# A change to a kernel

A Trainium2 kernel in Tile. Each change is traced through the code before it is run; then its result is given, and at the end why.

## The inputs

From the reference program:

~~~python
D_MODEL = 1024
BATCH = 1
SEQ = 256
DEPTH = 2
CHUNK = 64
N_A_LAYERS = max(1, DEPTH // 2)
N_B_LAYERS = DEPTH - N_A_LAYERS
GLA_HEADS = 4
GLA_DK = D_MODEL // 2 // GLA_HEADS
GLA_DV = D_MODEL // GLA_HEADS
GLA_GATE_RANK = 16
GLA_GATE_TAU = 16.0
GLA_HK = GLA_HEADS * GLA_DK
GLA_HV = GLA_HEADS * GLA_DV
GLA_IN = 2 * GLA_HK + 2 * GLA_HV + GLA_GATE_RANK
DIFF_HEADS = 8
DIFF_DH = D_MODEL // (2 * DIFF_HEADS)
DIFF_DV = 2 * DIFF_DH
DIFF_QK = DIFF_HEADS * DIFF_DH
Q_BLOCK = 128
REL_BUCKETS = 32
REL_MAX_DIST = 128
MOE_GROUPS = 4
MOE_EXPERTS_PER_GROUP = 4
MOE_EXPERTS = MOE_GROUPS * MOE_EXPERTS_PER_GROUP
MOE_TOPK = 2
MOE_FF = D_MODEL // 2
DEEPNORM_ALPHA = (2.0 * DEPTH) ** 0.25
DEEPNORM_BETA = (8.0 * DEPTH) ** -0.25
LN_EPS = 1e-5
NEG_INF = -1e30
D_CONV = 256
CONV_GROUPS = 4
CONV_WIDTH = 3
D_GMLP = 256
GMLP_HEADS = 4
GMLP_HEAD_DIM = D_GMLP // GMLP_HEADS
GMLP_CHUNK = 128
HEAD_DIM = 64
NSA_HEADS = 8
NSA_KV_HEADS = 2
NSA_GROUP = NSA_HEADS // NSA_KV_HEADS
def setup_inputs(seed=0):
    out = dict(first_inputs(seed))
    for name, value in second_inputs(seed + 1).items():
        if name != "x":
            out[name + "_2"] = value
    return out
def setup_inputs(seed=0):
    import zlib
    import numpy as np
    out = dict(_drawn_inputs(seed))
    spreads = {}
    factors = {'b_lam_k1': 8.0, 'b_lam_q2': 8.0, 'b_g_sub': 3.939, 'ck_b1_2': 2.935}
    for name, (base, spread) in spreads.items():
        noise = np.random.default_rng([zlib.crc32(name.encode()), seed]).standard_normal(out[name].shape)
        drawn = base * np.exp(spread * noise) if base else spread * noise
        out[name] = jnp.asarray(drawn.astype(out[name].dtype))
    for name, factor in factors.items():
        out[name] = (out[name] * factor).astype(out[name].dtype)
    return out
~~~

## The kernel

This version passes the check below. Parts that the changes do not touch are left out, as marked.

~~~python
import math
from contextlib import ExitStack
import concourse.bass as bass
import concourse.tile as tile
from concourse import mybir
from concourse.masks import make_identity
from concourse._compat import with_exitstack
F32 = mybir.dt.float32
F32R = mybir.dt.float32r
I32 = mybir.dt.int32
AF = mybir.ActivationFunctionType
ALU = mybir.AluOpType
AX = mybir.AxisListType.X
PSUM = bass.MemoryType.PSUM
DRAM = bass.MemoryType.DRAM
P = 128
T = 256
D = 1024
NK = D // P
# ... lines 20 to 23 left out
UNIT = 2048
# ... lines 25 to 36 left out
def block_kernel(ctx: ExitStack, tc: tile.TileContext, A: dict, out: bass.AP, stop=None, cap=CAP):
    nc = tc.nc
    V, S, G, PE = nc.vector, nc.scalar, nc.gpsimd, nc.tensor
    def pool(stack, **kw):
        return stack.enter_context(tc.tile_pool(**kw))
    def phase_pool(stack, name, bufs=1):
        return pool(stack, name=name, bufs=bufs, reuse_waits="tile")
    const = pool(ctx, name="const", bufs=1)
    stream = pool(ctx, name="stream", bufs=1)
    base = pool(ctx, name="base", bufs=1)
    tiny = pool(ctx, name="tiny", bufs=2)
    psum = pool(ctx, name="psum", bufs=2, space=PSUM)
    dram = pool(ctx, name="dram", bufs=1, space=DRAM)
    uid = [0]
    def nm(s):
        uid[0] += 1
        return f"{s}_{uid[0]}"
    def ps(tag):
        return psum.tile([P, 512], F32, tag=tag, name=nm(tag), bufs=4 if tag == "acc" else 2)
    next_unit = [0]
    behind = []
    def unit():
        u = next_unit[0]
        next_unit[0] += 1
        if u == 0:
            r = first
        else:
            r = stream.tile([P, UNIT], F32, tag="raw", name=f"raw{u}", bufs=RAW)
            nc.sync.dma_start(r, A["wts"][u])
        hi = stream.tile([P, UNIT], F32R, tag="hi", name=f"hi{u}", bufs=HL)
        lo = stream.tile([P, UNIT], F32R, tag="lo", name=f"lo{u}", bufs=HL)
        with ExitStack() as st:
            for ins in behind:
                st.enter_context(tc.issue_after(ins.ins))
            for c in range(2):
                s = slice(c * UNIT // 2, (c + 1) * UNIT // 2)
                split(hi[:, s], lo[:, s], r[:, s])
        return hi, lo
    def mm3(o, lh, ll, rh, rl, start, stop):
        PE.matmul(o, lh, rh, start=start, stop=False)
        PE.matmul(o, lh, rl, start=False, stop=False)
        PE.matmul(o, ll, rh, start=False, stop=stop)
    def split(hi, lo, src):
        return [S.copy(hi, src), V.tensor_tensor(lo, src, hi, op=ALU.subtract)]
    def row_bcast(eng, dst, src, offset, n):
        eng.dma_start(dst, bass.AP(tensor=src.tensor, offset=src.offset + offset, ap=[[0, dst.shape[0]], [1, n]]))
    x32 = base.tile([P, NK, T], F32, tag="x32", name="x32_0")
    first = stream.tile([P, UNIT], F32, tag="raw", name="raw0", bufs=RAW)
    for q in range(2):
        nc.sync.dma_start(x32[:, q * 4:q * 4 + 4, :], A["xT"][:, q * 4:q * 4 + 4, :])
        nc.sync.dma_start(first[:, q * 1024:q * 1024 + 1024], A["wts"][0][:, q * 1024:q * 1024 + 1024])
    ident = const.tile([P, P], F32, name="ident")
    make_identity(nc, ident)
    io = const.tile([P, P], F32, name="io")
    G.iota(io, pattern=[[1, P]], base=1, channel_multiplier=0, allow_small_or_imprecise_dtypes=True)
    jp = const.tile([P, P], F32, name="jp")
    G.iota(jp, pattern=[[1, P]], base=0, channel_multiplier=-1, allow_small_or_imprecise_dtypes=True)
    mhalf = const.tile([P, 8], F32, name="mhalf")
    G.memset(mhalf, -0.5)
    rev = const.tile([P, 4], F32, name="rev")
    for i in range(4):
        G.memset(rev[:, i:i + 1], 4.0 - i)
    upper = const.tile([P, P], F32, name="upper")
    V.tensor_scalar(upper, jp, 0.0, None, op0=ALU.is_gt)
    ones = const.tile([P, P], F32, name="ones")
    G.memset(ones, 1.0)
    lower64 = const.tile([P, P], F32, name="lower64")
    V.tensor_scalar(lower64, jp, 0.0, None, op0=ALU.is_lt)
# ... lines 105 to 110 left out
    V.tensor_scalar(mask_ge, jp, 0.0, None, op0=ALU.is_ge)
# ... lines 112 to 115 left out
    for qb in range(2):
        G.iota(cmp_end[:, qb], pattern=[[16, 15]], base=31 - qb * P, channel_multiplier=-1,
               allow_small_or_imprecise_dtypes=True)
    cmp_neg = const.tile([P, 2, 15], F32, name="cmp_neg")
    V.tensor_scalar(cmp_neg, cmp_end, 0.0, NEG, op0=ALU.is_gt, op1=ALU.mult)
    cmp_01 = const.tile([P, 2, 15], F32, name="cmp_01")
    V.tensor_scalar(cmp_01, cmp_end, 0.0, None, op0=ALU.is_le)
    base_e = const.tile([P, 4], F32, name="base_e")
    G.memset(base_e, math.e)
    def load_router(layer):
        rw = const.tile([P, NK, 20], F32, tag="route_w", name=nm("route_w"))
        rb = const.tile([P, 20], F32, tag="route_b", name=nm("route_b"))
        tc.keep_in_program_order(S.dma_start(rw, A["route_w"][layer]))
        row_bcast(S, rb, A["route_b"], layer * 20, 20)
        return rw, rb
    def rsqrt(dst, var, n):
        t = tiny.tile([P, 4], F32, tag="rs", name=nm("rs"), bufs=4)
        V.tensor_scalar(t[:, :n], var, EPS, None, op0=ALU.add)
        G.tensor_tensor(dst, t[:, :n], mhalf[:, :n], op=ALU.pow)
    ax = base.tile([P, 2, D], F32, name="ax")
    def new_pair():
        return (base.tile([P, NK, T], F32R, tag="xh", name=nm("xh")),
                base.tile([P, NK, T], F32R, tag="xl", name=nm("xl")))
    ln_idx = [0]
    def load_gb():
        i = ln_idx[0]
        ln_idx[0] += 1
        gb = base.tile([P, 2, D], F32, tag="gb", name=nm("gb"))
        row_bcast(S, gb.rearrange("p a b -> p (a b)"), A["lnp"], i * 2 * D, 2 * D)
        return gb
# ... lines 146 to 152 stand in the diff
            r = ax[:, tb, :]
            if self.accs is not None:
                for h in range(2):
                    sl = slice(h * 512, (h + 1) * 512)
                    V.scalar_tensor_tensor(r[:, sl], self.accs[tb][h], self.scale, r[:, sl],
                                           op0=ALU.mult, op1=ALU.add)
            st = tiny.tile([P, 2, 6], F32, tag="bst", name=nm("bst"))
            mv = tiny.tile([P, 2], F32, tag="mv", name=nm("mv"))
            rs = tiny.tile([P, 1], F32, tag="rstd", name=nm("rstd"))
            for h in range(2):
                V.bn_stats(st[:, h, :], r[:, h * 512:(h + 1) * 512])
            V.bn_aggr(mv, st.rearrange("p a b -> p (a b)"))
            rsqrt(rs, mv[:, 1:2], 1)
# ... lines 166 to 172 stand in the diff
                pt = ps("acc")
                for i in range(4):
                    k = q * 4 + i
                    PE.transpose(pt[:, i * P:(i + 1) * P], r[:, k * P:(k + 1) * P], ident)
                last = put((slice(None), slice(q * 4, q * 4 + 4), slice(tb * P, tb * P + P)),
                    pt.rearrange("p (a b) -> p a b", a=4))
            return last
    def ln_to_T(ln):
        pair = new_pair()
        def step(tb):
            r = ln.rows(tb)
            with tc.high_priority():
                behind[:] = ln.transposed(tb, r, lambda sl, p: split(pair[0][sl], pair[1][sl], p))
            S.mul(r, r, ALPHA)
        return pair, step
    def check_stop(name):
        if stop == name:
            for tb in range(2):
                nc.sync.dma_start(out[0, tb * P:(tb + 1) * P, :], ax[:, tb, :])
            raise Stop()
    def mm_B(o, x, u, cb, tb=None):
        wh, wl = u
        ts_ = slice(0, T) if tb is None else slice(tb * P, tb * P + P)
        for k in range(NK):
            s = slice(k * 256 + cb * P, k * 256 + cb * P + P)
            mm3(o[:, ts_], wh[:, s], wl[:, s], x[0][:, k, ts_], x[1][:, k, ts_], k == 0, k == NK - 1)
    def mm_A(o, x, u, tb, half=None):
        wh, wl = u
        ts_ = slice(tb * P, tb * P + P)
        n = 256 if half is None else 512
        for kk in range(UNIT // n):
            k = kk + (4 * half if half else 0)
            s = slice(kk * n, kk * n + n)
            mm3(o[:, :n], x[0][:, k, ts_], x[1][:, k, ts_], wh[:, s], wl[:, s], k == 0, k == NK - 1)
    def out_proj(y, us, tb, accs):
        ts_ = slice(tb * P, tb * P + P)
        for n, (wh, wl) in enumerate(us):
            for kb in range(2):
                k = n * 2 + kb
                for h in range(2):
                    s = slice(kb * 1024 + h * 512, kb * 1024 + h * 512 + 512)
                    mm3(accs[h], y[0][:, k, ts_], y[1][:, k, ts_], wh[:, s], wl[:, s], k == 0, k == NK - 1)
    def rows_to_T(r, y, tb, k0, nk, tags):
        for q in range(0, nk, 4):
# ... lines 217 to 220 left out
            sl = (slice(None), slice(k0 + q, k0 + q + n), slice(tb * P, tb * P + P))
            split(y[0][sl], y[1][sl], pt[:, :n * P].rearrange("p (a b) -> p a b", a=n))
    def gla():
        with ExitStack() as st:
            c = phase_pool(st, "gla")
            w = phase_pool(st, "glaw", 2)
            x = new_pair()
            for q in range(4):
                sl = (slice(None), slice(q * 2, q * 2 + 2), slice(None))
                split(x[0][sl], x[1][sl], x32[sl])
# ... lines 231 to 239 left out
            pk = [ps("acc"), ps("acc")]
# ... lines 241 to 243 left out
            pl = ps("ma")
            for k in range(NK):
                PE.matmul(pl[:16, :T], wlr[:, k, :], x32[:, k, :], start=k == 0, stop=k == NK - 1)
            S.copy(lrT[0:16, :], pl[:16, :T])
            v = c.tile([P, 2, D], F32, name="v")
            def values(h):
                us = [unit(), unit()]
                po = [ps("ma"), ps("mb")]
# ... lines 252 to 258 left out
            y = c.tile([P, 2, D], F32, name="y")
            zs = y[:, 0, :].rearrange("p (a b) -> p a b", a=2)
            t = y[:, 1, :].rearrange("p (a b) -> p a b", a=2)
            for tb in range(2):
                z = ps("acc")
# ... lines 264 to 271 left out
            for tb in range(2):
                after = ps("acc")
# ... lines 274 to 277 left out
            pd = ps("acc")
# ... lines 279 to 286 left out
            for i in range(2):
                u = unit()
                for cb in range(2):
                    o = ps(("ma", "mb")[cb])
# ... lines 291 to 293 left out
            tc.keep_in_program_order(S.dma_start(ax, A["x"].rearrange("o (t p) d -> p (o t) d", p=P)))
            for tb in range(2):
                S.mul(ax[:, tb, :], ax[:, tb, :], ALPHA)
            gn = c.tile([P, D], F32, name="gn")
            row_bcast(S, gn, A["a_g_norm"], 0, D)
            gb = load_gb()
            sg = c.tile([P, 2, D], F32, name="sg")
# ... lines 301 to 303 left out
            def norm(tb):
                ss = tiny.tile([P, 4], F32, tag="ss", name=nm("ss"))
                rs = tiny.tile([P, 4], F32, tag="rs4", name=nm("rs4"))
                for h in range(4):
                    sl = slice((h % 2) * 256, (h % 2) * 256 + 256)
                    scr = w.tile([P, 256], F32, tag="scr", name=nm("scr"))
                    S.activation(scr, po[tb][h // 2][:, sl], AF.Square, scale=1.0 / 16.0, accum_out=ss[:, h:h + 1])
                rsqrt(rs, ss, 4)
                V.tensor_tensor(sg[:, tb, :], sg[:, tb, :], gn, op=ALU.mult)
                for h in range(4):
                    sl = slice((h % 2) * 256, (h % 2) * 256 + 256)
                    V.scalar_tensor_tensor(y[:, tb, h * 256:(h + 1) * 256], po[tb][h // 2][:, sl], rs[:, h:h + 1],
                                           sg[:, tb, h * 256:(h + 1) * 256], op0=ALU.mult, op1=ALU.mult)
            for ch in range(4):
                tb, half = divmod(ch, 2)
                pt = slice(half * 64, half * 64 + 64)
                if half == 0:
                    po[tb] = [ps("acc"), ps("acc")]
                cur = w.tile([P, 4, 256], F32, tag="state", name=nm("state"))
                for hp in range(2):
                    pkv = ps(("ma", "mb")[hp])
# ... lines 325 to 330 left out
                    else:
                        for i in range(2):
                            h = hp * 2 + i
                            V.scalar_tensor_tensor(cur[:, h, :], prev[:, h, :], dec[:, h, ch:ch + 1],
                                                   pkv[:, i * 256:(i + 1) * 256], op0=ALU.mult, op1=ALU.add)
                o = ps("acc")
# ... lines 337 to 341 left out
                              qT[:, h, ch * 64:(ch + 1) * 64], cur[:, h, :], start=True, stop=True)
                prev = cur
                if half == 1:
                    norm(tb)
            yT = new_pair()
            us = [unit() for _ in range(4)]
            accs = []
            for tb in range(2):
                rows_to_T(y[:, tb, :], yT, tb, 0, NK, ("ma", "mb"))
                accs.append([ps("acc"), ps("acc")])
                out_proj(yT, us, tb, accs[tb])
            return LN(gb, accs), scratch, router
    def moe(layer, ln, wr, rb):
        XX = new_pair()
        xT = base.tile([P, NK, T], F32, tag="x32", name=nm("x32"))
        Xr = [[t[:, tb * 4:(tb + 1) * 4, :].rearrange("p a b -> p (a b)") for tb in range(2)] for t in XX]
        with ExitStack() as st:
            c = phase_pool(st, f"moe{layer}")
            w = phase_pool(st, f"moew{layer}", 2)
            sel_iota = io
            if cap != P:
                sel_iota = c.tile([P, P], F32, name="sel_iota")
                V.tensor_copy(sel_iota, io)
                V.memset(sel_iota[:, cap:], -1.0)
            oh = c.tile([P, 2, 4], F32, name="oh")
# ... lines 367 to 372 stand in the diff
                V.tensor_tensor(eq, eq, rev, op=ALU.mult)
                V.reduce_max(m, eq, axis=AX)
                V.tensor_scalar(eq, eq, m, None, op0=ALU.is_equal)
            routed = {}
            def route(tb):
                pl = ps("ma")
                for k in range(NK):
                    PE.matmul(pl[:, :20], xT[:, k, tb * P:(tb + 1) * P], wr[:, k, :], start=k == 0, stop=k == NK - 1)
                lg = c.tile([P, 20], F32, name=nm("lg"))
                V.tensor_tensor(lg, pl[:, :20], rb, op=ALU.add)
                gmax = c.tile([P, 1], F32, name=nm("gmax"))
                V.reduce_max(gmax, lg[:, 0:4], axis=AX)
                first_max(oh[:, tb, :], lg[:, 0:4], gmax)
                pp = ps("mb")
                for t in range(tb + 1):
                    PE.matmul(pp[:, 0:4], upper if t == tb else ones, oh[:, t, :], start=t == 0, stop=t == tb)
                V.scalar_tensor_tensor(posp[:, tb, :], pp[:, 0:4], 1.0, oh[:, tb, :], op0=ALU.add, op1=ALU.mult)
                routed[tb] = (lg, gmax)
            def slots(tb, g):
                return V.tensor_scalar(Pm[:, tb, g, :], sel_iota, posp[:, tb, g:g + 1], None, op0=ALU.is_equal)
            def weigh(tb):
                lg, gmax = routed[tb]
                def t4(s):
                    return c.tile([P, 4], F32, name=nm(s))
                def t1(s):
                    return c.tile([P, 1], F32, name=nm(s))
                o = oh[:, tb, :]
                ge, gs, es, pr, tmp = t4("ge"), t1("gs"), t4("es"), t4("pr"), c.tile([P, 4, 4], F32, name=nm("tmp"))
                V.tensor_scalar(ge, lg[:, 0:4], gmax, None, op0=ALU.subtract)
                V.tensor_tensor(tmp, lg[:, 4:20].rearrange("p (g e) -> p g e", g=4),
                                o[:, :, None].to_broadcast([P, 4, 4]), op=ALU.mult)
                V.reduce_sum(es, tmp.rearrange("p g e -> p e g"), axis=AX)
                emax, ss = t1("emax"), t1("es_s")
                V.reduce_max(emax, es, axis=AX)
                V.tensor_scalar(pr, es, emax, None, op0=ALU.subtract)
                for a, t in ((ge, gs), (pr, ss)):
                    G.tensor_tensor(a, base_e, a, op=ALU.pow)
                    V.reduce_sum(t, a, axis=AX)
                    V.reciprocal(t, t)
                V.tensor_scalar(pr, pr, ss, None, op0=ALU.mult)
                m1, m2, oh1, oh2, pr2 = t1("m1"), t1("m2"), t4("oh1"), t4("oh2"), t4("pr2")
                V.reduce_max(m1, pr, axis=AX)
                first_max(oh1, pr, m1)
                V.scalar_tensor_tensor(pr2, oh1, -2.0, pr, op0=ALU.mult, op1=ALU.add)
                V.reduce_max(m2, pr2, axis=AX)
                first_max(oh2, pr2, m2)
                V.tensor_tensor(oh1, oh1, oh2, op=ALU.add)
                V.tensor_tensor(m1, m1, m2, op=ALU.add)
                V.reciprocal(m1, m1)
                V.tensor_tensor(gs, gs, m1, op=ALU.mult)
                V.tensor_tensor(pr, pr, oh1, op=ALU.mult)
# ... lines 424 to 448 stand in the diff
                                PE.matmul(p[:, j * P:(j + 1) * P], Xr[i][tb][:, k * P:(k + 1) * P], Pg(tb),
                                          start=tb == 0, stop=tb == 1)
                        dst = res[i][:, q * 4:q * 4 + 4, :].rearrange("p a b -> p (a b)")
                        if i == 0:
                            S.copy(dst, p)
# ... lines 454 to 471 stand in the diff
                    PE.transpose(p[:, i * P:(i + 1) * P], h[:, i * P:(i + 1) * P], ident)
                return hidden_parts(p)
# ... lines 474 to 481 stand in the diff
                    ycur[0] = [ps("acc"), ps("acc")]
                for n in range(2):
                    dh, dl = unit()
                    for fb in range(2):
                        f = n * 2 + fb
                        for half in range(2):
# ... lines 488 to 495 stand in the diff
                    wh, wl = us[half] if us else unit()
                    for kk in range(4):
                        k = half * 4 + kk
                        s = slice(kk * 512, kk * 512 + 512)
                        mm3(o, xg[0][:, k, :], xg[1][:, k, :], wh[:, s], wl[:, s], k == 0, k == NK - 1)
                return o
            def prepare(g):
                Pg = lambda tb: Pm[:, tb, g, :]
                if g:
                    for tb in range(2):
                        slots(tb, g)
                return gather(Pg), Pg
            u0 = [unit(), unit()]
            for tb in range(2):
                with tc.high_priority():
                    r = ln.rows(tb)
                    act = ln.transposed(tb, r, lambda sl, p: S.copy(xT[sl], p))
                    route(tb)
                    behind[:] = [act, slots(tb, 0)]
                split(Xr[0][tb], Xr[1][tb], r)
            gb = load_gb()
            nxt = prepare(0)
            pend = None
            for e in range(16):
                g = e // 4
                if e % 4 == 0:
                    xg, Pg = nxt
                pg_ = GU(xg, "ma", None if e else u0)
                if e == 0:
# ... lines 525 to 530 stand in the diff
                if pend:
                    hT = hidden_T(pend[1])
                sgt = w.tile([P, 512], F32, tag="sg", name=nm("sg"))
                S.activation(sgt, pg_, AF.Silu)
                pu_ = GU(xg, "mb")
                h = w.tile([P, 512], F32, tag="h", name=nm("h"))
                V.scalar_tensor_tensor(h, sgt, cs[:, e % 4:e % 4 + 1], pu_, op0=ALU.mult, op1=ALU.mult)
                if pend:
                    down(pend[0], *hT, pend[2])
# ... lines 540 to 554 stand in the diff
                    Pf = c.tile([P, 2, P], F32R, tag="Pf", name=nm("Pf"))
                    io2 = w.tile([P, P], F32, tag="h", name=nm("io2"))
                    V.tensor_scalar(io2, io, float(cap), None, op0=ALU.add)
# ... lines 558 to 566 stand in the diff
                    for e in range(g * 4, g * 4 + 4):
                        gu = []
                        for which in range(2):
                            o = ps(("ma", "mb")[which])
                            src = (A["moe_w_gate"], A["moe_w_up"])[which]
                            for k in range(NK):
                                wt = c.tile([P, D], F32, tag="wt", name=nm("wt"))
                                nc.sync.dma_start(wt[:, :512], src[layer, e, k * P:(k + 1) * P, :])
                                PE.matmul(o, x32g[:, k, :], wt[:, :512], start=k == 0, stop=k == NK - 1)
                            gu.append(o)
                        sgt = w.tile([P, 512], F32, tag="sg", name=nm("sg"))
                        S.activation(sgt, gu[0], AF.Silu)
                        h = w.tile([P, 512], F32, tag="h", name=nm("h"))
                        V.scalar_tensor_tensor(h, sgt, cs[:, e % 4:e % 4 + 1], gu[1], op0=ALU.mult, op1=ALU.mult)
                        p = ps("ma")
                        for i in range(4):
                            PE.transpose(p[:, i * P:(i + 1) * P], h[:, i * P:(i + 1) * P], ident)
                        hT = w.tile([P, 4, P], F32, tag="sg", name=nm("hTf"))
                        V.tensor_copy(hT.rearrange("p a b -> p (a b)"), p)
                        for f in range(4):
                            wt = c.tile([P, D], F32, tag="wt", name=nm("wt"))
                            nc.sync.dma_start(wt, A["moe_w_down"][layer, e, f * P:(f + 1) * P, :])
# ... lines 589 to 596 stand in the diff
        tab, oneh = c[:, 0:8], c[:, 512:896]
        tabb = c[:, 1024:2048].rearrange("p (h q) -> p h q", h=8)
        tc.keep_in_program_order(S.dma_start(tab, A["rel_table"]))
        S.dma_start(oneh, A["buckets"])
        V.tensor_copy(tabb, tab[:, :, None].to_broadcast([32, 8, P]))
        for half in range(2):
            rr = base.tile([P, 4, 384], F32, tag="x32", name=nm("rr"))
            for i in range(4):
                p = ps(("ma", "mb")[i % 2])
                PE.matmul(p[:, :384], tabb[:, half * 4 + i, :], oneh, start=True, stop=True)
                S.copy(rr[:, i, :], p[:, :384])
            S.dma_start(scratch[:, half * 4:half * 4 + 4, :], rr)
        return scratch
    def diff(scratch, ln):
        x, ln_step = ln_to_T(ln)
        with ExitStack() as st:
            c = phase_pool(st, "diff")
            w = phase_pool(st, "diffw", 2)
            Tb = c.tile([P, 8, 256], F32, name="Tb")
            S.dma_start(Tb, bass.AP(tensor=scratch.tensor, offset=scratch.offset + 127,
                                    ap=[[8 * 384 - 1, P], [384, 8], [1, 256]]))
            V.memset(Tb[0:64, :, 192:256], NEG)
            lm = c.tile([P, 4, 64], F32, name="lm")
            for i, n in enumerate(("b_lam_q1", "b_lam_k1", "b_lam_q2", "b_lam_k2")):
                row_bcast(S, lm[:, i, :], A[n], 0, 64)
# ... lines 622 to 629 left out
            V.tensor_scalar(lam, lam, LAMBDA_INIT, None, op0=ALU.add)
# ... lines 631 to 635 left out
            v = c.tile([P, 2, D], F32, name="v")
            def proj_v(h, lead=None):
                us = [unit(), unit()]
                for tb in range(2):
                    if lead:
                        lead(tb)
                    o = ps("acc")
# ... lines 643 to 646 left out
            def proj_qk(i, j, cb, u):
                o = ps("acc")
# ... lines 649 to 655 left out
            def scores(h, qb):
                blk, off = divmod(h, 2)
                hs = slice(off * 64, off * 64 + 64)
# ... lines 659 to 663 left out
                p = ps("ma")
# ... lines 665 to 667 left out
                for i in range(2):
                    V.scalar_tensor_tensor(pr[:, i, :nk], p[:, i * 256:i * 256 + nk], 0.125, bias,
                                           op0=ALU.mult, op1=ALU.add)
                V.reduce_max(mx, pr[:, :, :nk], axis=AX)
# ... lines 672 to 681 left out
            def weights_T(h, qb):
                pr = prs.pop((h, qb))
                pt = ps("mb")
# ... lines 685 to 693 left out
            def fill_v(tb):
                if tb == 0:
                    held["v"] = [unit(), unit()]
                o = ps("acc")
# ... lines 698 to 702 left out
            gb = load_gb()
# ... lines 704 to 714 left out
            accs = []
            for qb in range(2):
                pos_ = [ps("ma"), ps("mb")]
# ... lines 718 to 721 left out
                for hq in range(2):
                    ss = tiny.tile([P, 4], F32, tag="ss", name=nm("ss"))
                    rs = tiny.tile([P, 4], F32, tag="rs4", name=nm("rs4"))
# ... lines 725 to 728 left out
                    rsqrt(rs, ss, 4)
                    for i in range(4):
                        h = hq * 4 + i
                        V.scalar_tensor_tensor(y[:, qb, h * P:(h + 1) * P], pos_[hq][:, i * P:(i + 1) * P],
                                               rs[:, i:i + 1], gsub, op0=ALU.mult, op1=ALU.mult)
                rows_to_T(y[:, qb, :], yT, qb, 0, NK, ("acc",))
                accs.append([ps("acc"), ps("acc")])
                out_proj(yT, us, qb, accs[qb])
            return LN(gb, accs), router
    def ffn(ln):
        x, ln_step = ln_to_T(ln)
        with ExitStack() as st:
            w = phase_pool(st, "ffn", 2)
            nf = 2 * FF_PAIRS
            def h_pair(f):
                return (w.tile([P, T], F32R, tag="hh", name=nm("hh"), bufs=4),
                        w.tile([P, T], F32R, tag="hl", name=nm("hl"), bufs=4))
            def down(f, hT, dw, tb):
                fb = f % 2
                for h in range(2):
                    s = slice(fb * 1024 + h * 512, fb * 1024 + h * 512 + 512)
                    mm3(accs[tb][h], hT[0][:, tb * P:(tb + 1) * P], hT[1][:, tb * P:(tb + 1) * P],
                        dw[0][:, s], dw[1][:, s], f == 0, f == nf - 1)
            def rows_gu(ug, uu, tb):
                pg, pu = ps("ma"), ps("mb")
# ... lines 754 to 760 left out
            def rows_T(h, hTs, tb, tag):
                pt = ps(tag)
                ts_ = slice(tb * P, tb * P + P)
                for fb in range(2):
                    PE.transpose(pt[:, fb * P:(fb + 1) * P], h[:, fb * P:(fb + 1) * P], ident)
                for fb in range(2):
                    split(hTs[fb][0][:, ts_], hTs[fb][1][:, ts_], pt[:, fb * P:(fb + 1) * P])
            ug, uu = unit(), unit()
            hs = []
            for tb in range(2):
                ln_step(tb)
                hs.append(rows_gu(ug, uu, tb))
            gb = load_gb()
            accs = [[ps("acc") for _ in range(2)] for _ in range(2)]
            hTs = [h_pair(0), h_pair(1)]
            dw = unit()
            for tb in range(2):
                rows_T(hs[tb], hTs, tb, ("ma", "mb")[tb])
            todo = [(fb, hTs[fb], dw) for fb in range(2)]
            for pair in range(1, FF_PAIRS - 1):
                ug, uu = unit(), unit()
                dw = None
                for fb in range(2):
                    f = pair * 2 + fb
                    pg, pu = ps("ma"), ps("mb")
# ... lines 786 to 791 left out
                    hT = h_pair(f)
                    split(hT[0], hT[1], h)
                    if dw is None:
                        dw = unit()
                    todo.append((f, hT, dw))
                    while len(todo) > 1:
                        a = todo.pop(0)
                        for tb in range(2):
                            down(*a, tb)
# ... lines 801 to 804 left out
            for tb in range(2):
                h = rows_gu(ug, uu, tb)
                while todo:
                    a = todo.pop(0)
                    for t in range(2):
                        down(*a, t)
                rows_T(h, hTs, tb, ("ma", "mb")[tb])
                for fb in range(2):
                    down(f + fb, hTs[fb], dw, tb)
            return LN(gb, accs, 0.5)
    def mixer(l, ln):
        x, ln_step = ln_to_T(ln)
        with ExitStack() as st:
            c = phase_pool(st, f"mix{l}")
            w = phase_pool(st, f"mixw{l}", 2)
            w1 = []
            for i in range(2):
                w1.append(base.tile([P, 16, P], F32, tag=("x32", "gb")[i], name=nm("w1")))
# ... lines 823 to 832 left out
            split(glw[0][:, :, 0:24], glw[1][:, :, 0:24], wgl)
# ... lines 834 to 845 left out
            for tb in range(2):
                ln_step(tb)
                o = ps("ma")
                mm_A(o, x, uv, tb)
                S.copy(vv[:, tb, :], o[:, :256])
                o = ps("mb")
# ... lines 852 to 856 left out
            for i in range(2):
                o = ps(("ma", "mb")[i])
# ... lines 859 to 867 left out
                kxs.append(kx)
# ... lines 869 to 871 left out
            for i in range(2):
                o = ps("acc")
                mm_B(o, x, uu, i)
                S.activation(uT[:, i, :], o[:, :T], AF.Gelu_apprx_tanh)
                p = ps("acc")
# ... lines 877 to 879 left out
                V.tensor_tensor(b1, p[:, 30:31], pcol[:, 32 + i:33 + i], op=ALU.add)
                hci = c.tile([P, 30], F32, name=f"hc{i}")
                S.activation(hci, p[:, :30], AF.Gelu_apprx_tanh, bias=b1)
                hc.append(hci)
            gt = c.tile([P, 2, 8, 3], F32, name="gt")
            p = ps("acc")
# ... lines 886 to 889 left out
            p = ps("acc")
            for tb in range(2):
                PE.transpose(p[:, tb * 32:(tb + 1) * 32], gT[:, tb * P:(tb + 1) * P], ident[0:32, 0:32])
            V.tensor_scalar(gt.rearrange("p t h b -> p t (h b)"),
                            p[:, :64].rearrange("p (t e) -> p t e", t=2)[:, :, 0:24], 0.5, 0.5,
                            op0=ALU.mult, op1=ALU.add)
            for tb in range(2):
                bst = tiny.tile([P, 6], F32, tag="bst1", name=nm("bst1"))
                mv = tiny.tile([P, 2], F32, tag="mv", name=nm("mv"))
                rs = tiny.tile([P, 1], F32, tag="rstd", name=nm("rstd"))
                V.bn_stats(bst, vg[:, tb, :])
                V.bn_aggr(mv, bst)
                rsqrt(rs, mv[:, 1:2], 1)
                V.scalar_tensor_tensor(vg[:, tb, :], vg[:, tb, :], mv[:, 0:1], gmb[:, 0, :],
                                       op0=ALU.subtract, op1=ALU.mult)
                V.scalar_tensor_tensor(vg[:, tb, :], vg[:, tb, :], rs, gmb[:, 1, :], op0=ALU.mult, op1=ALU.add)
            kT = c.tile([P, 2, T], F32, name="kT")
            u = unit()
            for cb in range(2):
                o = ps("acc")
# ... lines 910 to 912 left out
            p = ps("ma")
# ... lines 914 to 918 left out
            p = ps("mb")
# ... lines 920 to 926 left out
            for i in range(2):
                u = unit()
                for cb in range(2):
                    o = ps("acc")
# ... lines 931 to 935 left out
            def fill_conv(i, cb):
                if cb == 0:
                    held["u"] = unit()
                o = ps("acc")
# ... lines 940 to 942 left out
            def fill_gmlp():
                for hp in range(2):
                    p = ps("acc")
# ... lines 946 to 950 left out
                    V.tensor_tensor(yb[:, hp, :].rearrange("p (c q) -> p c q", c=2),
                                    p[:, :T].rearrange("p (c q) -> p c q", c=2),
                                    bsb[:, hp, None, :].to_broadcast([P, 2, P]), op=ALU.add)
# ... lines 954 to 957 left out
            def cmp_scores(qb):
# ... lines 959 to 961 left out
                for g in range(2):
                    pc = ps("ma")
                    for r in range(4):
                        PE.matmul(pc[:, r * 15:r * 15 + 15], qT[g * 64:(g + 1) * 64, r, qb * P:(qb + 1) * P],
                                  kcT[g * 64:(g + 1) * 64, :], start=True, stop=True)
                    V.scalar_tensor_tensor(sc[:, g * 4:g * 4 + 4, :],
                                           pc[:, :60].rearrange("p (a b) -> p a b", a=4), 0.125,
                                           cmp_neg[:, qb, None, :].to_broadcast([P, 4, 15]),
                                           op0=ALU.mult, op1=ALU.add)
                m8 = tiny.tile([P, 8], F32, tag="m8", name=nm("m8"))
                V.reduce_max(m8, sc, axis=AX)
# ... lines 973 to 975 left out
                V.reduce_sum(s8, sc, axis=AX)
# ... lines 977 to 981 left out
            def cmp_T(cp):
                pt = ps("mb")
# ... lines 984 to 993 left out
            def scores(n):
# ... lines 995 to 1001 left out
                p = ps("ma")
# ... lines 1003 to 1005 left out
                V.scalar_tensor_tensor(pr3, p.rearrange("p (a b) -> p a b", a=per), 0.125,
                                       mask_causal[:, None, 256 - nk:].to_broadcast([P, per, nk]),
                                       op0=ALU.mult, op1=ALU.add)
                V.reduce_max(mx[:, :per], pr3, axis=AX)
# ... lines 1010 to 1017 left out
            def weights_T(n):
                pr = prs.pop(n)
                pt = ps("mb")
# ... lines 1021 to 1026 left out
            def values(n):
# ... lines 1028 to 1030 left out
                if qb not in oacc:
                    oacc[qb] = ps("acc")
# ... lines 1033 to 1042 left out
            orow = base.tile([P, 2, 512], F32, tag="x32", name=nm("orow"))
            gb = load_gb()
            mix = {}
            def rows_out(qb):
                S.copy(orow[:, qb, :], oacc[qb])
                rows_to_T(orow[:, qb, :], mix["yT"], qb, 4, 4, ("mb",))
            def convolve():
# ... lines 1050 to 1052 left out
                for cb in range(2):
                    cw = lambda i: pcol[:, 34 + cb * 3 + i:35 + cb * 3 + i]
                    V.tensor_scalar(ya[:, cb, :], ha[:, cb, :], cw(2), None, op0=ALU.mult)
                    V.scalar_tensor_tensor(ya[:, cb, 1:], ha[:, cb, :T - 1], cw(1), ya[:, cb, 1:],
                                           op0=ALU.mult, op1=ALU.add)
                    V.scalar_tensor_tensor(ya[:, cb, 2:], ha[:, cb, :T - 2], cw(0), ya[:, cb, 2:],
                                           op0=ALU.mult, op1=ALU.add)
                V.tensor_tensor(ya, ya, ba, op=ALU.mult)
                yT = mix["yT"] = new_pair()
                split(yT[0][:, 0:2, :], yT[1][:, 0:2, :], ya)
                split(yT[0][:, 2:4, :], yT[1][:, 2:4, :], yb)
            cps = [cmp_scores(0)]
            NS = len(steps)
            for n in range(NS + 3):
                if n < NS:
                    scores(n)
                if n == 2:
                    cps.append(cmp_scores(1))
                if fills:
                    fills.pop(0)()
                if n in (1, 4):
                    cTs.append(cmp_T(cps[len(cTs)]))
# ... lines 1075 to 1078 left out
                if n == 7:
# ... lines 1080 to 1082 left out
                    accs = [[ps("acc"), ps("acc")]]
                    out_proj(mix["yT"], us, 0, accs[0])
            rows_out(1)
            accs.append([ps("acc"), ps("acc")])
            out_proj(mix["yT"], us, 1, accs[1])
            return LN(gb, accs)
# ... lines 1089 to 1112 left out
        for tb in range(2):
# ... lines 1114 to 1117 left out
def _layout(inputs):
    import numpy as np
    g = {k: np.asarray(v) for k, v in inputs.items()}
    def cols(w):
        n = w.shape[1] // 256
        return w.reshape(8, P, n, 256).transpose(2, 1, 0, 3).reshape(n, P, UNIT)
    def halves(w):
        n = w.shape[1] // 512
        return w.reshape(2, 4, P, n, 512).transpose(3, 0, 2, 1, 4).reshape(2 * n, P, UNIT)
    def rows(w):
        n = w.shape[0] // 256
        return w.reshape(n, 2, P, 1024).transpose(0, 2, 1, 3).reshape(n, P, UNIT)
# ... lines 1130 to 1133 left out
    def moe(l):
# ... lines 1135 to 1137 left out
        for e in range(16):
            units.extend([gw[e], uw[e]])
            if e:
                units.append(dw[e - 1])
        units.append(dw[15])
# ... lines 1143 to 1146 left out
    units.append(wv[0:2])
    for j in range(2):
        for p_ in parts:
            units.append(p_[j:j + 1])
    units += [wv[2:4], rows(g["b_w_out"][0])]
    moe(1)
    def ffn(n, l):
        gw, uw = cols(g[f"ffn{n}_gate_2"][l]), cols(g[f"ffn{n}_up_2"][l])
        dw = rows(g[f"ffn{n}_down_2"][l])
        units.append(np.stack([gw, uw, dw], 1).reshape(-1, P, UNIT))
    for l in range(2):
# ... lines 1158 to 1160 left out
        for s in (np.concatenate([w[:, 2176:2304], w[:, 2432:2560]], 1), w[:, 1024:1280],
# ... lines 1162 to 1164 left out
            units.append(cols(s))
        units.append(rows(g["w_out_2"][l]))
        ffn(2, l)
    flat = np.empty((N_UNITS, P, UNIT), np.float32)
    at = 0
# ... lines 1170 to 1215 left out
def kernel(**inputs):
# ... lines 1217 to 1223 left out
    out = nc.dram_tensor("out_0_dram", (1, T, D), F32, kind="ExternalOutput").ap()
# ... lines 1225 to 1228 left out
~~~

## The check

Each version is built for the chip and then run in the instruction-level simulator with its race detector on. The run must end, and the outputs must be finite and agree with the reference within bounds. A version can fail by a data race, a semaphore race, a deadlock, NaN or inf, wrong values, a read of memory that it has not written, or a refusal by the build. The simulator fills memory that was never written with NaN and refuses most reads of bytes that still belong to an earlier tile. Tile gives a tile its slot at its first write; tiles of one tag take their slots in the order in which the code first writes them, while other ready work may be reordered; a deadlock over slots is found when the kernel is built.

## Change 1, to the kernel above

~~~diff
--- before.py
+++ after.py
@@ -146,7 +146,13 @@
     class LN:
         def __init__(self, gb, accs=None, scale=1.0):
             self.gb, self.accs, self.scale = gb, accs, scale
+            self.last = None
         def rows(self, tb):
+            if tb:
+                with tc.issue_after(self.last.ins):
+                    return self._high(tb)
+            return self._high(tb)
+        def _high(self, tb):
             with tc.high_priority():
                 return self._rows(tb)
         def _rows(self, tb):
@@ -166,7 +172,8 @@
             for h in range(2):
                 sl = slice(h * 512, (h + 1) * 512)
                 V.scalar_tensor_tensor(r[:, sl], r[:, sl], mv[:, 0:1], self.gb[:, 0, sl], op0=ALU.subtract, op1=ALU.mult)
-                V.scalar_tensor_tensor(r[:, sl], r[:, sl], rs, self.gb[:, 1, sl], op0=ALU.mult, op1=ALU.add)
+                self.last = V.scalar_tensor_tensor(r[:, sl], r[:, sl], rs, self.gb[:, 1, sl],
+                                                   op0=ALU.mult, op1=ALU.add)
             return r
         def transposed(self, tb, r, put):
             for q in range(2):
@@ -367,6 +374,8 @@
             posp = c.tile([P, 2, 4], F32, name="posp")
             Pm = c.tile([P, 2, 4, P], F32R, name="Pm")
             comb = c.tile([P, 2, 4, 4], F32, name="comb")
+            cnt = c.tile([P, 1], F32, name="cnt")
+            cnti = c.tile([P, 1], I32, name="cnti")
             def first_max(eq, val, mx):
                 m = tiny.tile([P, 1], F32, tag="fm", name=nm("fm"))
                 V.tensor_scalar(eq, val, mx, None, op0=ALU.is_equal)
@@ -424,25 +433,25 @@
                 V.tensor_scalar(pr, pr, gs, None, op0=ALU.mult)
                 V.tensor_tensor(comb[:, tb], o[:, :, None].to_broadcast([P, 4, 4]),
                                 pr[:, None, :].to_broadcast([P, 4, 4]), op=ALU.mult)
-            def group_weights(Pg, g, tag):
-                p = ps("acc")
+            def group_weights(Pg, g, tag, bank="acc"):
+                p = ps(bank)
                 for tb in range(2):
                     PE.matmul(p[:, 0:4], Pg(tb).bitcast(F32), comb[:, tb, g, :], start=tb == 0, stop=tb == 1)
                 cs = w.tile([P, 4], F32, tag="cs" + tag, name=nm("cs"))
                 V.tensor_copy(cs, p[:, 0:4])
                 return cs
-            def group_PT(Pg, tag):
-                p = ps("acc")
+            def group_PT(Pg, tag, bank="acc"):
+                p = ps(bank)
                 for tb in range(2):
                     PE.transpose(p[:, tb * P:(tb + 1) * P], Pg(tb).bitcast(F32), ident)
                 PT = w.tile([P, T], F32R, tag="PT" + tag, name=nm("PT"))
                 S.copy(PT, p[:, :T])
                 return PT
-            def gather(Pg):
+            def gather(Pg, banks=("acc", "acc")):
                 res = [w.tile([P, NK, P], F32R, tag=f"xg{i}", name=nm("xg")) for i in range(2)]
                 for q in range(2):
                     for i in range(2):
-                        p = ps("acc")
+                        p = ps(banks[i])
                         for j in range(4):
                             k = q * 4 + j
                             for tb in range(2):
@@ -454,18 +463,24 @@
                         else:
                             V.tensor_copy(dst, p)
                 return res
-            def scatter(PT, yacc):
+            def scatter(PT, yacc, banks=("acc", "acc")):
                 yhl = base.tile([P, 2, D], F32R, tag="x32", name=nm("yhl"))
                 yh, yl = yhl[:, 0, :], yhl[:, 1, :]
                 for h in range(2):
                     split(yh[:, h * 512:(h + 1) * 512], yl[:, h * 512:(h + 1) * 512], yacc[h])
+                res = []
+                for tb in range(2):
+                    res.append([ps(banks[h]) for h in range(2)])
+                    for h in range(2):
+                        sl = slice(h * 512, (h + 1) * 512)
+                        PE.matmul(res[tb][h], PT[:, tb * P:(tb + 1) * P], yh[:, sl], start=True, stop=False)
+                        PE.matmul(res[tb][h], PT[:, tb * P:(tb + 1) * P], yl[:, sl], start=False, stop=True)
+                return res
+            def add(res):
                 for tb in range(2):
                     for h in range(2):
-                        p = ps("acc")
                         sl = slice(h * 512, (h + 1) * 512)
-                        PE.matmul(p, PT[:, tb * P:(tb + 1) * P], yh[:, sl], start=True, stop=False)
-                        PE.matmul(p, PT[:, tb * P:(tb + 1) * P], yl[:, sl], start=False, stop=True)
-                        V.tensor_tensor(ax[:, tb, sl], ax[:, tb, sl], p, op=ALU.add)
+                        V.tensor_tensor(ax[:, tb, sl], ax[:, tb, sl], res[tb][h], op=ALU.add)
             def hidden_T(h):
                 p = ps("acc")
                 for i in range(4):
@@ -474,8 +489,9 @@
             def hidden_parts(p):
                 hh = w.tile([P, 4, P], F32R, tag="hh", name=nm("hh"))
                 hl = w.tile([P, 4, P], F32R, tag="hl", name=nm("hl"))
-                split(hh.rearrange("p a b -> p (a b)"), hl.rearrange("p a b -> p (a b)"), p)
+                hidden_last[:] = split(hh.rearrange("p a b -> p (a b)"), hl.rearrange("p a b -> p (a b)"), p)
                 return hh, hl
+            hidden_last = []
             ycur = [None]
             def down(e, hh, hl, PT):
                 if e % 4 == 0:
@@ -488,8 +504,8 @@
                             s = slice(fb * 1024 + half * 512, fb * 1024 + half * 512 + 512)
                             mm3(ycur[0][half], hh[:, f, :], hl[:, f, :], dh[:, s], dl[:, s],
                                 e % 4 == 0 and f == 0, e % 4 == 3 and f == 3)
-                if e % 4 == 3:
-                    scatter(PT, ycur[0])
+                if e % 4 == 3 and PT is not None:
+                    add(scatter(PT, ycur[0]))
             def GU(xg, tag, us=None):
                 o = ps(tag)
                 for half in range(2):
@@ -525,6 +541,11 @@
                     for tb in range(2):
                         weigh(tb)
                         S.mul(ax[:, tb, :], ax[:, tb, :], ALPHA)
+                    pc = ps("acc")
+                    for tb in range(2):
+                        PE.matmul(pc[:, 0:4], ones, oh[:, tb, :], start=tb == 0, stop=tb == 1)
+                    V.reduce_max(cnt, pc[:, 0:4], axis=AX)
+                    V.tensor_copy(cnti, cnt)
                 if e % 4 == 0:
                     cs = group_weights(Pg, g, "")
                     PT = group_PT(Pg, "")
@@ -540,15 +561,7 @@
                 if e % 4 == 3 and g < 3:
                     nxt = prepare(g + 1)
                 pend = (e, h, PT)
-            down(15, *hidden_T(pend[1]), pend[2])
             behind.clear()
-            pc = ps("ma")
-            for tb in range(2):
-                PE.matmul(pc[:, 0:4], ones, oh[:, tb, :], start=tb == 0, stop=tb == 1)
-            cnt = c.tile([P, 1], F32, name="cnt")
-            V.reduce_max(cnt, pc[:, 0:4], axis=AX)
-            cnti = c.tile([P, 1], I32, name="cnti")
-            V.tensor_copy(cnti, cnt)
             n_max = nc.values_load(cnti[0:1, 0:1], min_val=0, max_val=T)
             with tc.If(n_max > cap):
                 for g in range(4):
@@ -558,9 +571,9 @@
                     for tb in range(2):
                         V.tensor_scalar(Pf[:, tb, :], io2, posp[:, tb, g:g + 1], None, op0=ALU.is_equal)
                     Pg = lambda tb: Pf[:, tb, :]
-                    xg = gather(Pg)
-                    cs = group_weights(Pg, g, "f")
-                    PT = group_PT(Pg, "f")
+                    xg = gather(Pg, ("ma", "mb"))
+                    cs = group_weights(Pg, g, "f", "ma")
+                    PT = group_PT(Pg, "f", "mb")
                     x32g = c.tile([P, NK, P], F32, tag="x32g", name=nm("x32g"))
                     V.tensor_tensor(x32g, xg[0].bitcast(F32), xg[1].bitcast(F32), op=ALU.add)
                     yacc = [ps("acc"), ps("acc")]
@@ -589,8 +602,12 @@
                             for half in range(2):
                                 PE.matmul(yacc[half], hT[:, f, :], wt[:, half * 512:(half + 1) * 512],
                                           start=e % 4 == 0 and f == 0, stop=e % 4 == 3 and f == 3)
-                    scatter(PT, yacc)
-        return LN(gb)
+                    add(scatter(PT, yacc, ("ma", "mb")))
+            hT = hidden_T(pend[1])
+            down(15, *hT, None)
+            behind[:] = hidden_last
+            accs = scatter(pend[2], ycur[0])
+        return LN(gb, accs)
     def rel_bias():
         scratch = dram.tile([P, 8, 384], F32, name="bias_dram")
         c = base.tile([32, 2048], F32, tag="gb", name="relb")
~~~

### Trace

1. Hunks, in order.
 - H1/H2: `LN` gains `last`. `rows(1)` traces under `tc.issue_after(self.last.ins)`. The second affine op, on `ax`, is recorded.
 - H3: `cnt` and `cnti` ([P,1]) move to the head of pool `c`.
 - H4: `group_weights`, `group_PT` and `gather` take PSUM tags as arguments.
 - H5: `scatter` returns four PSUM tiles, and `add` does the sums into `ax`.
 - H6: `hidden_last` keeps the two split instructions.
 - H7: `down` scatters only if `PT is not None`.
 - H8: the count is taken at e == 0 from an "acc" tile.
 - H9: `down(15)` leaves its place before the `If`.
 - H10/H11: the `If` body uses "ma" and "mb"; after it come `hidden_T`, `down(15)` and `scatter`, and `LN(gb, accs)` is returned.

2. H1/H2. Is `self.last` ever None at `rows(1)`? `if tb:` guards the use. The callers printed, `step(tb)` inside `for tb in range(2)` and the loop in `moe`, call tb 0 first, which sets it at h = 0 and again at h = 1. The last instruction is on V, so the edges go only from V instructions of `rows(1)` back to a V instruction traced earlier. The `rsqrt` pow is on G and carries no edge. What `rows(0)` needs is bn_stats, the G pow, `gb` and `accs[0]`, none of which comes from `rows(1)`. No cycle. The callers at lines 1114 to 1117 are left out.

3. H3/H8. Who writes `oh` before the new count reads it? `route(tb)` runs `first_max(oh[:, tb, :], ...)` for both tb before the expert loop. `PE.matmul(pc[:, 0:4], ones, oh[:, tb, :], start=tb == 0, stop=tb == 1)` puts column sums in every partition; `reduce_max` gives the largest group, and `tensor_copy` makes it I32. `values_load(cnti[0:1, 0:1], ...)` still follows, and V has long written `cnti`. `pc` takes one "acc" bank and V frees it at once. At e = 0 `ycur` is not yet allocated, so four slots serve `gather`, `pc`, `group_weights` and `group_PT` in turn.

4. H5 in the main loop. `ps("acc")` has 4 slots, "ma" 2 and "mb" 2, which is all 8 banks. At e = 4, `down(3, ...)` ends group 0 with `ycur` holding 2 slots. `hidden_T`'s bank is freed by its split; those of `group_weights` and `group_PT` are freed by their copies. `scatter` first splits both halves of `ycur` into `yhl`, then res[0] takes the two free banks. res[1] needs `ycur`'s two banks. Can those fail to come free? They need only the S copies and V subtracts, traced before any res matmul, and neither reads res. So res[1] is written, and `add` empties all four. `down(4)` in iteration 5 asks for new `ycur` banks after that. The same holds at e = 8 and 12. Each group is two matmuls, start then stop, in its own bank. Closed.

5. H9: what now lives across the `If`? `ycur` of group 3 (2 acc banks, accumulated through e = 14), `h` of e = 15, and `PT` of g = 3.
 PSUM in the body: `yacc` takes two "acc", so 2 + 2 = 4, exactly full. `gather(Pg, ("ma", "mb"))` writes ma, mb, ma, mb, each copied out. `group_weights` uses ma and `group_PT` mb, each copied out. `gu` uses one each, `p = ps("ma")` one more: at most 2 ma and 1 mb are held. `scatter(PT, yacc, ("ma", "mb"))` writes two tiles of each, drained by `add`. For g = 1, `yacc` waits for group 0's split reads, which precede it. No third acc pair is asked for.
 `ycur`'s accumulation bits are in banks nobody else starts in while the tile is live; the Trainium skill's PSUM page limits what a starting matmul clears to its own bank, so the open sum survives the body.

6. Tag "h" has bufs 2 and one slot is now pinned by h15. In the body, `io2` takes h14's slot (h14 was transposed in iteration 15). `Pf` reads `io2`, which frees it. Then per expert: V writes `h`, PE transposes it, V copies `hT`, V writes the next `h`. One slot suffices, since each transpose comes before V's next `h`. Does allocation insist on strict rotation, which would hit h15's slot? Slots come from a free pool, and the loop already runs `gather`'s four acc tiles past a pinned `ycur`. Closed. Tag "sg": sgt15 is dead once h15 is written; in the body sgt and `hTf` hold two at most.

7. Other tags in the body. `xg0`/`xg1` of g = 3 had their last read in `GU` of e = 15. "csf" and "PTf" are separate from "cs" and "PT", so `pend[2]` stays intact. "x32": each `yhl` is freed by its scatter matmuls, and the tail's `yhl` comes after. "hh" and "hl" are not written in the body.

8. Tail. `hidden_T(pend[1])` reads h15 through an acc bank: with `ycur` at 2 and `yacc` dead, one is free. `down(15, *hT, None)`: 15 % 4 = 3, so no new `ycur` is allocated; units come from `unit()`, which the `If` body never calls, so `units.append(dw[15])` still matches. The stop flag falls at f = 3. The PT guard skips the inner scatter. `scatter(pend[2], ycur[0])` then fills four acc banks as in step 4. All of it stands inside the ExitStack, so `w` is open.

9. `behind[:] = hidden_last`: two instructions with `.ins`, traced after the `If`, so later `unit()` edges point backwards and do not cross the branch. `down(15)`'s own units ran with `behind` empty after `behind.clear()`.

10. The consumer. `LN(gb, accs)` with scale 1.0 runs `acc*1 + r` on V with one PSUM and one SBUF input. That is legal, since the Trainium skill allows at most one PSUM tensor input on VectorE. `ax` was scaled by ALPHA at e == 0 and overflow sums arrive via `add` in the body, so the value equals the old in-place sum.
 Do four full acc banks block the next phase? `rows(0)` on V needs no acc tile and frees two; its transposes then fit; `rows(1)` frees the rest. In `diff`, `proj_v` calls `lead(tb)` before `ps("acc")`; in `ffn`, `rows_gu` uses ma and mb. `moe` never receives its own `accs`. The middle of `diff` before the lead is partly left out, but an earlier acc request there would be waiting on V's rows, which do not wait on it.

11. Weighing. No step found a race, a missing write or a cycle. The new SBUF tiles merely moved. The riskiest new access is `ycur` and h15 held open over the `If` while `yacc` fills "acc"; it closes on `gather(Pg, ("ma", "mb"))` with `scatter(PT, yacc, ("ma", "mb"))`, which leave acc at exactly four. What doubt remains is a slot deadlock found by the build. The forecast is a pass.

Verdict before the run: it passes the check (chance of passing: 85 in 100).

### Result

The version deadlocked.

~~~text
DeadlockException: Deadlock detected!
Tile gb_833_5609 (needed by I-5610, InstDMACopy from kernel.py::82) is waiting for a slot of tag 'gb' of pool 'base' (bufs=1); all of that tag's slots are held by gb_101_1087.
Tile io2_304_3580 (needed by I-3578, BassTileConditionalBlock from kernel.py::566) is waiting for a slot of tag 'h' of pool 'moew0' (bufs=2); only 1 of that tag's slots is held (by h_302_3522), but this control-flow block can't start until as many are free as its body uses.
Tile raw117_5549 (needed by I-5550, InstDMACopy from kernel.py::65) is waiting for a slot of tag 'raw' of pool 'stream' (bufs=5); all of that tag's slots are held by raw112_5241, raw113_5249, raw114_5369, raw115_5429, raw116_5489.
If the tiles on a line above must be live at the same time, raise bufs= for their tag or give some of them another tag.
  line 1242, in kernel: with tile.TileContext(nc, schedule_with_timeline_sim=True) as tc:
~~~

## Trying a fix

The `h` line of the message is the root: the block at kernel.py::566 needs slots of `h` in `moew0` (bufs=2), while h_302 holds one. That tile is expert 15's `h`, kept live because the change moved `hidden_T(pend[1])` behind the `If`. Step 6 counted one slot as enough, since `io2` and each `h` die in turn, yet the block did not start with one free; it can't start until as many are free as its body uses. The same rule likely catches `acc`: eight `yacc` tiles over four groups use its four banks, while `ycur` holds two. The `gb` and `raw` lines follow from work stuck behind the block. The body has to avoid both tags held across it. Idle `hh` has the same slot size, and `ma`/`mb` can hold `yacc`, so the postponed tail stays intact.

~~~diff
--- before.py
+++ after.py
@@ -567,5 +567,5 @@
                 for g in range(4):
                     Pf = c.tile([P, 2, P], F32R, tag="Pf", name=nm("Pf"))
-                    io2 = w.tile([P, P], F32, tag="h", name=nm("io2"))
+                    io2 = w.tile([P, P], F32, tag="hh", name=nm("io2"))
                     V.tensor_scalar(io2, io, float(cap), None, op0=ALU.add)
                     for tb in range(2):
@@ -577,5 +577,5 @@
                     x32g = c.tile([P, NK, P], F32, tag="x32g", name=nm("x32g"))
                     V.tensor_tensor(x32g, xg[0].bitcast(F32), xg[1].bitcast(F32), op=ALU.add)
-                    yacc = [ps("acc"), ps("acc")]
+                    yacc = [ps("ma"), ps("mb")]
                     for e in range(g * 4, g * 4 + 4):
                         gu = []
@@ -590,5 +590,5 @@
                         sgt = w.tile([P, 512], F32, tag="sg", name=nm("sg"))
                         S.activation(sgt, gu[0], AF.Silu)
-                        h = w.tile([P, 512], F32, tag="h", name=nm("h"))
+                        h = w.tile([P, 512], F32, tag="hh", name=nm("h"))
                         V.scalar_tensor_tensor(h, sgt, cs[:, e % 4:e % 4 + 1], gu[1], op0=ALU.mult, op1=ALU.mult)
                         p = ps("ma")
~~~

The block no longer uses `h` or `acc`, so h_302 and `ycur` may stay live. `down(14)` frees `hh` before it. No pool grows. The new risk is `ma`/`mb`: `yacc` pins one slot of each, `gu` and then `p` take the other in turn, and `scatter` gets its second pair once the splits read `yacc`. That closes at two each. A fault in left-out lines of the next phase could still surface, but a pass is expected. Chance of passing: 84 in 100.

The patched version passed the check.

The run confirms that the block can be scheduled and the outputs hold, though not on a chip. The patch cures the fault, but `yacc` in "ma" and "mb" was not tested alone and gives up spare banks. "The body has to avoid both tags" is too strong: for "h", reading h15 before the `If` also frees the slot. "`gu` and then `p` take the other in turn" holds for "ma"; in "mb" the body's `p` takes none.

## Why change 1 failed

A Tile `If` is scheduled as one unit and starts only when as many slots of a tag are free as its body uses for tiles first written there; the rule comes from the message. A tile whose last reader stands behind the block and cannot be reordered ahead of it closes a cycle when it holds a slot that the block needs free. Before the change, `down(15, *hidden_T(pend[1]), pend[2])` ahead of the `If` gave back the slot of `h` and the banks of `ycur`.

On a chip. The build stops while the instructions are being ordered, so no program exists and nothing reaches a chip.

The trace in hindsight. Step 6 went wrong at "One slot suffices, since each transpose comes before V's next `h`". That assumed that the body takes slots one at a time as its instructions are reached. The printed code showed both halves: `io2` and `h` were written in the body under `tag="h"` with two buffers, and the last read of h15 stood after the block.

Step 6's appeal to `gather` beside a pinned `ycur` proved nothing about the block, since that code is outside any `If`. Step 5 counted acc by peak use too, "2 + 2 = 4, exactly full". Whether acc would also have blocked is not shown: the message does not name it, and the patched version moved `yacc` off that tag in the same run. Step 11 named `ycur` and h15 held over the `If` as the riskiest access, but closed it on PSUM tags alone, although h15 is an SBUF tile.

To carry over. When a change moves the last reader of a tile from before a Tile `If` to after it, check whether the body writes tiles of that tile's tag: the block starts only when as many slots are free as its body uses for tiles first written there, which here was both slots of the tag.
